# A change to a kernel

A Trainium2 kernel in raw Bass. Each change is traced through the code before it is run; then its result is given, and at the end why.

## The inputs

From the reference program:

~~~python
D_MODEL = 1024
BATCH = 1
SEQ = 2048
DEPTH = 1
DEC_BATCH = 8
DEC_SEQ = 1
PAST_LEN = 4096
PAGE_SIZE = 128
GLA_HEADS = 4
GLA_DV = D_MODEL // 2 // GLA_HEADS
GLA_DK = GLA_DV // 2
GLA_WIDTH = GLA_HEADS * GLA_DV
GLA_KWIDTH = GLA_HEADS * GLA_DK
GLA_RANK = 16
GLA_TAU = 16.0
GLA_CHUNK = 64
SWA_HEADS = 8
SWA_HD = 64
SWA_KV_HEADS = 2
SWA_GROUP = SWA_HEADS // SWA_KV_HEADS
SWA_WIDTH = SWA_HEADS * SWA_HD
SWA_KVWIDTH = SWA_KV_HEADS * SWA_HD
WINDOW = 128
MIX_WIDTH = GLA_WIDTH + SWA_WIDTH
EPS = 1e-6
NEG_INF = -1e30
SPLITS = (GLA_KWIDTH, GLA_KWIDTH, GLA_WIDTH, GLA_WIDTH, GLA_RANK,
          SWA_WIDTH, SWA_KVWIDTH, SWA_KVWIDTH, SWA_WIDTH)
IN_WIDTH = sum(SPLITS)
SPLIT_POINTS = [int(o) for o in np.cumsum(SPLITS)[:-1]]
kernel_name = "hymba_gla_swa_sink_step"
_drawn_inputs = setup_inputs
def setup_inputs(seed: int = 0) -> dict:
    key = jax.random.key(seed)
    ks = jax.random.split(key, 16)
    w_buf = min(WINDOW, PAST_LEN)
    f32 = jnp.float32
    return {
        "x_prompt": jax.random.normal(ks[0], (BATCH, SEQ, D_MODEL), f32),
        "x_sample": jax.random.normal(ks[1], (DEC_BATCH, DEC_SEQ, D_MODEL), f32),
        "state_gla": 0.5 * jax.random.normal(ks[2], (DEPTH, DEC_BATCH, GLA_HEADS, GLA_DK, GLA_DV), f32),
        "cache_win_k": jax.random.normal(ks[3], (DEPTH, DEC_BATCH, w_buf, SWA_KV_HEADS, SWA_HD), f32),
        "cache_win_v": jax.random.normal(ks[4], (DEPTH, DEC_BATCH, w_buf, SWA_KV_HEADS, SWA_HD), f32),
        "norm_in": 1.0 + 0.01 * jax.random.normal(ks[5], (DEPTH, D_MODEL), f32),
        "w_in": jax.random.normal(ks[6], (DEPTH, D_MODEL, IN_WIDTH), f32) * D_MODEL ** -0.5,
        "w_gate_up": jax.random.normal(ks[7], (DEPTH, GLA_RANK, GLA_KWIDTH), f32) * GLA_RANK ** -0.5,
        "b_gate": 0.1 * jax.random.normal(ks[8], (DEPTH, GLA_KWIDTH), f32),
        "gla_norm": 1.0 + 0.01 * jax.random.normal(ks[9], (DEPTH, GLA_DV), f32),
        "attn_sinks": 0.5 * jax.random.normal(ks[10], (DEPTH, SWA_HEADS), f32),
        "w_out": jax.random.normal(ks[11], (DEPTH, MIX_WIDTH, D_MODEL), f32) * MIX_WIDTH ** -0.5,
        "norm_f": 1.0 + 0.01 * jax.random.normal(ks[12], (D_MODEL,), f32),
    }
def setup_inputs(seed=0):
    import zlib
    import numpy as np
    out = dict(_drawn_inputs(seed))
    spreads = {}
    factors = {'norm_in': 3.645, 'gla_norm': 40.334, 'attn_sinks': 64.0, 'norm_f': 33.31}
    for name, (base, spread) in spreads.items():
        noise = np.random.default_rng([zlib.crc32(name.encode()), seed]).standard_normal(out[name].shape)
        drawn = base * np.exp(spread * noise) if base else spread * noise
        out[name] = __import__('jax').numpy.asarray(drawn.astype(out[name].dtype))
    for name, factor in factors.items():
        out[name] = (out[name] * factor).astype(out[name].dtype)
    return out
~~~

## The kernel

This version passes the check below. Parts that the changes do not touch are left out, as marked.

~~~python
from contextlib import ExitStack
import concourse.bass as bass
from concourse import mybir
F32 = mybir.dt.float32
F16 = mybir.dt.float16
BF16 = mybir.dt.bfloat16
I32 = mybir.dt.int32
ALU = mybir.AluOpType
ACT = mybir.ActivationFunctionType
AX = mybir.AxisListType
P = 128
D = 1024
DT = D // P
SEQ = 2048
NT = SEQ // P
NS = 8
EPS = 1e-6
TAU = 16.0
HG, DK, DV = 4, 64, 128
FT = HG * DK // P
KVH, GRP, HD = 2, 4, 64
RANK = 16
STACK = 64 + RANK
GROUPS = [("gqk", 512), ("sq", 512), ("sklow", 272), ("gv", 512), ("gg", 512), ("sg", 512)]
COL = {}
_c = 0
for _name, _n in GROUPS:
    COL[_name] = _c
    _c += _n
IN_W = _c
OUT_GROUPS = 2
NG = len(GROUPS) + OUT_GROUPS
# ... lines 33 to 44 left out
PREP = [2, 0, 1, 3, 4, 5, 6, 7]
# ... lines 46 to 67 left out
class Events:
    def __init__(self, sem, names):
        self.sem, self.names = sem, names
    def at(self, name, t):
        return t.n * len(self.names) + (self.names.index(name) + 1)
    def wait(self, eng, name, t):
        if not (t.static and t.off < 0):
            eng.wait_ge(self.sem, self.at(name, t))
class Ring:
    def __init__(self, banks, full, freed, filled):
        self.banks, self.full, self.freed = banks, full, freed
# ... lines 79 to 85 left out
    def bank(self, name, t):
        return self.banks[self.place[name, t.n] % 2]
    def wait_full(self, eng, name, t):
        eng.wait_ge(self.full, self.place[name, t.n] + 1)
    def wait_freed(self, eng, name, t):
        who, rank = self.release[name, t.n]
        eng.wait_ge(self.freed[who], rank)
# ... lines 93 to 99 left out
def bcast(ap, axis, n):
    ap = ap.unsqueeze(axis)
    shape = list(ap.shape)
    shape[axis] = n
    return ap.broadcast_to(shape)
def hymba_step_kernel(nc, xT_d, xq_d, xsT_d, xs_d, w_d, gin_d, gout_d, wgu_d, bg_d, sink_d, normf_d, normfT_d,
                      state_d, kcT_d, vc_d, sinks_s_d, ident_d, tri_d, lvl_d, leafscan_d, band_d, older_d, window_d,
                      y_d, ys_d, Sp_d, kp_d, vp_d, Ss_d, ksT_d, vs_d):
    with ExitStack() as ctx:
        def sb(name, shape, dt=F32):
            return ctx.enter_context(nc.sbuf_tensor(name, shape, dt))
        def sem(name):
            return ctx.enter_context(nc.semaphore(name))
        w_region = sb("w_in_hi_lo", [P, DT * IN_W])
        w_half = w_region[:, :].bitcast(F16).rearrange("p (s d c) -> p s d c", s=2, d=DT)
        w_hi, w_lo = w_half[:, 0], w_half[:, 1]
# ... lines 116 to 123 stand in the diff
        gk = sb("gla_k", [P, 2, FT, P])
        gv = sb("gla_v", [P, 2, HG * DV])
        q16 = sb("win_q_hi_lo", [P, 2, 2, GRP, P], F16)
        k16 = sb("win_k_hi_lo", [P, 2, 2, 2 * P], F16)
# ... lines 128 to 146 left out
        gates = part(D)
        PT = part(2 * 2 * 2 * P).bitcast(F16).rearrange("p (s m l h c) -> p s m l h c", s=2, m=2, l=2, h=2)
        assert at[0] == 4096
        EX = part(8 * FT * P).rearrange("p (s f c) -> p s f c", s=8, f=FT)
# ... lines 151 to 188 left out
        inv = sb("inv_scale", [P, NG])
# ... lines 190 to 196 left out
        isc = sb("row_unscale", [P, 2])
# ... lines 198 to 223 left out
        pj_filled = [(u, n, reader[u]) for u, n in (
            ("bc", 0), ("sklow", 0), ("bc", 1), ("gqk", 0), ("sq", 0), ("sklow", 1), ("gv", 0), ("gqk", 1), ("sq", 1),
            ("gv", 1), ("gg", 0), ("sg", 0), ("gg", 1), ("sg", 1), ("bc", 2), ("gqk", 2), ("bc", 3))]
        for n in range(1, NT - 1):
# ... lines 228 to 237 stand in the diff
                           "s0", "s1", "s2", "s3", "leaf0", "leaf1", "L1", "L2", "y0", "y1")
                        if on_pe(n) or u not in ("leaf0", "leaf1")])
        tr_filled = []
        for n in range(NT):
# ... lines 242 to 261 left out
        act_u = Events(sem("act_norm"), ["ssq", "ln", "exp", "hi"])
        dve_u = Events(sem("dve_norm"), ["ms", "n0", "n1", "rstd", "diag", "lo"])
        act_g = Events(sem("act_gla"), ["az", "ez", "l1", "leaf", "E"])
        dve_g = Events(sem("dve_gla"), ["mz", "la", "lc", "scan", "D", "leaf", "Q", "QF", "L16"])
        pool_g = Events(sem("pool_gla"), ["leaf", "D"])
        pool_w = Events(sem("pool_win"), ["gs"])
        win_kept = Events(sem("window_kept"), ["win"])
        dve_w = Events(sem("dve_win"), ["m0", "m1", "m2", "m3", "esi", "den", "rden"])
        act_w = Events(sem("act_win"), ["p0", "p1", "p2", "p3", "es"])
        act_q = Events(sem("act_query_hi"), ["qh"])
        dve_k = Events(sem("dve_key_hi"), ["kh", "gh"])
        act_p = Events(sem("act_probs_hi"), ["h0", "h1", "h2", "h3"])
        dve_p = Events(sem("dve_probs"), ["k0", "k1", "k2", "k3"])
        dve_v = Events(sem("dve_values"), ["vd", "vh", "vl"])
# ... lines 276 to 279 left out
        pe_pv = Events(sem("pe_pv"), ["pv0", "pv1", "pv2", "pv3"])
        pe_o = Events(sem("pe_gla_out"), ["o"])
        dve_o = Events(sem("dve_out"), ["sg", "amw", "oms", "on0", "on1", "orstd", "gg", "am", "amc", "rsc", "rscs", "gsc0",
                                        "gsc1", "isc"])
        dve_f = Events(sem("dve_final"), ["hms", "hn0", "hn1", "hr", "y"])
        act_o = Events(sem("act_out"), ["oss", "oln", "oexp", "hi0", "hi1", "hss", "hln", "hexp"])
        kT_in = sem("sample_keys_in")
# ... lines 287 to 300 stand in the diff
            return w_region[:, w_at[0] - n:w_at[0]]
        s_states_at = [xq[:, :].rearrange("p (b f c) -> p b f c", b=NS // 2, f=FT),
                       xT[:, :, :].rearrange("p d c -> p (d c)").rearrange("p (b f c) -> p b f c", b=NS // 2, f=FT)]
        s_early = u_hi[:, 1].rearrange("p d c -> p (d c)").bitcast(F32)
# ... lines 305 to 309 left out
        s_km = [m.rearrange("p (b c) -> p b c", b=2)[0:NS] for m in (
            u_lo[:, 1].rearrange("p d c -> p (d c)").bitcast(F32),
            q16[:, 0].rearrange("p l f c -> p (l f c)").bitcast(F32),
            wpart(2 * HG * DK), wpart(2 * HG * DK))]
        s_qs = wpart(NS * (NS * 8 + 8))
        s_p = wpart(P)[0:NS * 8]
        s_st = wpart(8)[0:NS * 8]
# ... lines 317 to 324 stand in the diff
        s_on = wpart(7 * NS * HG).rearrange("p (s c) -> p s c", s=7)
        s_am = wpart(6 * NS).rearrange("p (s b) -> p s b", s=6)
        s_hn = wpart(6 * NS).rearrange("p (s b) -> p s b", s=6)
        s_sink = sb("sample_sinks", [NS * 8, 2])
# ... lines 329 to 331 left out
        def after(eng, step):
            who, name = step.split("_")
            smp[who].wait(eng, name, Tile(0))
# ... lines 335 to 372 left out
        def _(sp):
            def load_xT(t):
                n = t.tokens
                if not (t.static and t.off < 1):
                    dve_u.wait(sp, "lo", t + -1)
# ... lines 378 to 494 left out
        def _(pe):
            def split_product(out, terms, start=True, stop=True):
                last = len(terms) - 1
                for i, (a_hi, a_lo, b_hi, b_lo) in enumerate(terms):
                    nc.tensor.matmul(out, a_hi, b_hi, start=start and i == 0, stop=False)
                    nc.tensor.matmul(out, a_hi, b_lo, start=False, stop=False)
                    mm = nc.tensor.matmul(out, a_lo, b_hi, start=False, stop=stop and i == last)
                return mm
# ... lines 503 to 508 left out
            def features(t, bank, at_, c0, ntile, step=P):
                n = t.tokens
                for f in range(ntile):
                    c = c0 + f * P
                    mm = split_product(bank[:, at_ + f * step:at_ + f * step + n],
                                       [(w_hi[:, d, c:c + P], w_lo[:, d, c:c + P],
                                         u_hi[:, t.p, d, 0:n], u_lo[:, t.p, d, 0:n]) for d in range(DT)])
                return mm
# ... lines 517 to 553 left out
            def proj(t, name, d1=DT, between={}):
# ... lines 555 to 670 left out
            def gla_out(t):
# ... lines 672 to 696 left out
            def turn_out(t, g):
# ... lines 698 to 705 left out
                tp.then_inc(tr.full, 1)
            def out_proj(t, g, d0=0, d1=DT):
# ... lines 708 to 722 left out
                if d1 == DT:
                    mm.then_inc(at_ring.full, 1)
            S = Tile(NT)
            def s_begin(name):
                pj.wait_free(pe, name, S)
                return pj.bank(name, S)
            def s_turn_low():
                bank = s_begin("low")
                pj.wait_freed(pe, "sklow", S)
                nc.tensor.transpose(bank[0:RANK, 0:NS], glow[:, :], ident[0:NS, 0:NS]).then_inc(pj.full, 1)
            def s_gate_up():
                bank = s_begin("z")
                pj.wait_freed(pe, "low", S)
                for f in range(FT):
                    mm = nc.tensor.matmul(bank[:, f * NS:f * NS + NS], wgu[0:RANK, f * P:f * P + P], glT[:, :],
                                          start=True, stop=True)
                mm.then_inc(pj.full, 1)
            def s_turn_keys():
# ... lines 741 to 744 left out
                tp.then_inc(pj.full, 1)
            def s_scores():
                bank = s_begin("sc")
                pj.wait_freed(pe, "sq", S)
                after(pe, "dve_kT")
                for b in range(NS):
                    mm = nc.tensor.matmul(bank[0:NS * 8, 0:P], s_qs[:, NS * 8 * b:NS * 8 * (b + 1)], s_kT[:, b, :],
                                          start=b == 0, stop=b == NS - 1)
                mm.then_inc(pj.full, 1)
            def s_outer(r):
                bank = s_begin(f"kv{r}")
                after(pe, f"pool_km{r}")
                pe.wait_ge(s_gv_taken, 1)
                for b in range(2):
                    for h in range(HG):
                        c, o = (2 * b + h // 2) * DV, DK * (h % 2)
                        mm = nc.tensor.matmul(bank[o:o + DK, c:c + DV], s_km[r][:, b, h * DK:h * DK + DK],
                                              gv[0:NS, S.p, h * DV:h * DV + DV], start=True, stop=True)
                mm.then_inc(pj.full, 1)
            def s_turn_probs():
                bank = s_begin("pT")
                after(pe, "dve_pn")
                nc.tensor.transpose(bank[:, 0:NS * 8], s_p, ident[0:NS * 8, 0:NS * 8]).then_inc(pj.full, 1)
            def s_values():
                bank = s_begin("pv")
                pj.wait_freed(pe, "pT", S)
                pe.wait_ge(v_in, 48)
# ... lines 772 to 782 stand in the diff
                mm = rows(S, accG, 0, COL["gv"], 512, d0, d1)
                if d1 == DT:
                    mm.then_inc(s_gv_full, 1)
            def s_gla_out(b0, b1):
                bank = pj.bank("o", S)
                if b0 == 0:
                    s_begin("o")
                    pj.wait_freed(pe, "kv3", S)
# ... lines 791 to 796 left out
                if b1 == NS:
                    mm.then_inc(pj.full, 1)
            def s_sum(name, step, src):
                bank = s_begin(name)
# ... lines 801 to 815 stand in the diff
                nc.tensor.matmul(accS[:, 0:2 * P], idle[:, 0:P], idle, start=True, stop=True)
            pe.wait_ge(ones_set, 1)
            gain_sum()
# ... lines 819 to 842 left out
            def body(t):
                nxt = t + 1
# ... lines 845 to 883 left out
                if early:
# ... lines 885 to 890 left out
                    out_proj(t, 0, 5)
                    out_proj(t, 1)
                    proj(t + 2, "gqk")
                    bc(t + 3)
# ... lines 895 to 956 stand in the diff
            def square_rows(t):
                n, s = t.tokens, xst[0:t.tokens, t.p]
                act.wait_ge(xq_in, (t.n + 1) * 16)
                nc.scalar.activation(xq[0:n, :], xq[0:n, :], ACT.Square, accum_out=s[:, 0:1]).then_inc(act_u.sem, 1)
            def norm_rows(t):
# ... lines 962 to 965 left out
                nc.scalar.activation(s[:, 3:4], s[:, 2:3], ACT.Exp, scale=-0.5).then_inc(act_u.sem, 1)
            def split_u(t):
# ... lines 968 to 971 left out
                nc.scalar.copy(u_hi[:, t.p, :, 0:n], xT[:, :, 0:n]).then_inc(act_u.sem, 1)
            def take_qk(t):
# ... lines 974 to 977 left out
                nc.scalar.activation(gk[:, t.p, :, 0:n], bank[:, 2:4, 0:n], ACT.Identity,
                                     scale=inv[:, 0:1]).then_inc(pj.freed["act"], 1)
            def take_sq(t):
                n = t.tokens
                pj.wait_full(act, "sq", t)
                bank = pj.bank("sq", t)[:, :].rearrange("p (f c) -> p f c", f=4)
                if t.sample:
# ... lines 985 to 990 left out
                    q.then_inc(pj.freed["act"], 1)
                else:
                    nc.scalar.activation(q16[:, t.p, 0], bank, ACT.Identity, scale=V_UNIT).then_inc(act_q.sem, 1)
            def take_gate(t, g):
# ... lines 995 to 1003 left out
                nc.scalar.activation(gates[0:n, g * 512:g * 512 + 512], pj.bank(name, t)[0:n, :], ACT.Silu,
                                     scale=inv[0:n, 4 + g:5 + g]).then_inc(pj.freed["act"], 1)
            def take_gv(t):
                pj.wait_full(act, "gv", t)
                nc.scalar.activation(gv[:, t.p, :], pj.bank("gv", t)[:, :], ACT.Identity, scale=inv[:, 3:4]
                                     ).then_inc(pj.freed["act"], 1)
            def take_low(t):
                tr.wait_full(act, "glT", t)
                nc.scalar.copy(glT16[:, :], tr.bank("glT", t).bitcast(F16)[0:STACK, 0:P]).then_inc(tr.freed["act"], 1)
            def first_take_low():
                act.wait_ge(low_turned, 1)
                nc.scalar.copy(glT16[:, :], accS[:, :].bitcast(F16)[0:STACK, 0:P]).then_inc(low_taken, 1)
            def log_gate(t):
# ... lines 1017 to 1022 left out
                nc.scalar.activation(EX[:, 1], EX[:, 1], ACT.Exp, scale=-1.0).then_inc(act_g.sem, 1)
# ... lines 1024 to 1042 left out
            def probs_hi(t, u):
# ... lines 1044 to 1048 left out
                nc.scalar.activation(PT[:, u % 2, 0, 0], tr.bank(f"pt{u}", t)[:, 0:2 * P].rearrange(
                    "p (h c) -> p h c", h=2), ACT.Identity, scale=P_TOP).then_inc(act_p.sem, 1)
# ... lines 1051 to 1059 left out
            def take_kst(t):
                tr.wait_full(act, "KST", t)
                nc.scalar.copy(KST[:, :], tr.bank("KST", t)[:, 0:2 * P]).then_inc(tr.freed["act"], 1)
            def head_norm(t):
# ... lines 1064 to 1072 left out
                nc.scalar.activation(ost[0:n, 3, :], ost[0:n, 2, :], ACT.Exp, scale=-0.5).then_inc(act_o.sem, 1)
            def take_out(t, g):
                n = t.tokens
                tr.wait_full(act, f"og{g}", t)
                bank = tr.bank(f"og{g}", t)[:, :].rearrange("p (f c) -> p f c", f=4)
                nc.scalar.copy(ogT_hi[:, 4 * g:4 * g + 4, 0:n], bank[:, :, 0:n]).then_inc(act_o.sem, 1)
            def split_out(t):
                dve_o.wait(act, "rscs", t)
# ... lines 1081 to 1089 left out
            def final_root(t):
# ... lines 1091 to 1094 left out
                nc.scalar.activation(hst[0:n, 3:4], hst[0:n, 2:3], ACT.Exp, scale=-0.5).then_inc(act_o.sem, 1)
            def hi_w(i):
# ... lines 1097 to 1099 left out
                src, hi = staged(i), w_slice(PREP[i], w_hi, wo_hi)
# ... lines 1101 to 1104 left out
            def s_step(out, x, fn, **kw):
                nc.scalar.activation(out, x, fn, **kw).then_inc(smp["act"].sem, 1)
            def s_take_gv():
                act.wait_ge(s_gv_full, 1)
                nc.scalar.activation(gv[0:NS, S.p, :], accG[0:NS, :], ACT.Identity, scale=inv[0:NS, 3:4]
                                     ).then_inc(s_gv_taken, 1)
            def s_take_kt():
                pj.wait_full(act, "kt", S)
                nc.scalar.copy(s_kt, pj.bank("kt", S)[0:NS, 0:HG * DK]).then_inc(pj.freed["act"], 1)
            def s_take_kv():
                pj.wait_full(act, "sklow", S)
                bank = pj.bank("sklow", S)
                nc.scalar.activation(glow[:, :], bank[0:NS, 2 * P:2 * P + RANK], ACT.Identity, scale=inv[0:NS, 2:3])
                nc.scalar.activation(s_knew[:, :], bank[:, 0:NS], ACT.Identity, scale=inv[:, 2:3])
                nc.scalar.activation(s_vnew, bank[0:NS, P:2 * P], ACT.Identity, scale=inv[0:NS, 2:3]
                                     ).then_inc(pj.freed["act"], 1)
            def s_low():
# ... lines 1122 to 1132 stand in the diff
                s_step(s_z[:, 1], s_z[:, 0], ACT.Abs)
                after(act, "act_az")
                s_step(s_z[:, 1], s_z[:, 1], ACT.Exp, scale=-1.0)
                after(act, "act_ez")
                s_step(s_z[:, 1], s_z[:, 1], ACT.Ln, bias=1.0)
# ... lines 1138 to 1140 left out
            def s_probs():
                after(act, "dve_nm")
                s_step(s_st[:, 3:4], s_sink[:, 0:1], ACT.Exp, bias=s_st[:, 1:2])
                nc.scalar.activation(s_p, pj.bank("sc", S)[0:NS * 8, 0:P], ACT.Exp, bias=s_st[:, 1:2],
                                     accum_out=s_st[:, 4:5]).then_inc(pj.freed["act"], 1)
# ... lines 1146 to 1173 left out
            def body(t):
                nxt = t + 1
# ... lines 1176 to 1228 left out
                    final_square(t)
                    take_qk(t + 2)
                else:
                    take_qk(t + 2)
# ... lines 1233 to 1264 stand in the diff
            s_rsqrt(s_hn[:, 1, :], s_hn[:, 2, :], s_hn[:, 3, :], "hs", ["hln"])
        @block.vector
        def _(dve):
            V = nc.vector
# ... lines 1269 to 1277 left out
            def mean_square(t):
                s = xst[0:t.tokens, t.p]
                act_u.wait(dve, "ssq", t)
                V.tensor_scalar(s[:, 1:2], s[:, 0:1], 1.0 / D, EPS, ALU.mult, ALU.add).then_inc(dve_u.sem, 1)
# ... lines 1282 to 1288 left out
            def scale_u(t):
# ... lines 1290 to 1295 left out
                u.then_inc(pj.freed["dve"], 1)
            def split_u(t):
                n = t.tokens
                act_u.wait(dve, "hi", t)
                V.tensor_tensor(u_lo[:, t.p, :, 0:n], xT[:, :, 0:n], u_hi[:, t.p, :, 0:n],
                                ALU.subtract).then_inc(dve_u.sem, 1)
            def take_kv(t):
                pj.wait_full(dve, "sklow", t)
# ... lines 1304 to 1310 left out
                low = bank[:, 2 * P:2 * P + RANK]
                V.tensor_scalar(g[:, 0:RANK], low, V_UNIT, None, ALU.mult).then_inc(dve_k.sem, 1)
# ... lines 1313 to 1317 left out
                V.scalar_tensor_tensor(out=g[:, 32:32 + RANK], in0=low, scalar=V_UNIT, in1=g[:, 0:RANK],
                                       op0=ALU.mult, op1=ALU.subtract).then_inc(pj.freed["dve"], 1)
            def split_v(t):
                v = v16[:, t.p]
                pj.wait_freed(dve, "sklow", t)
# ... lines 1323 to 1329 left out
            def take_sq(t):
                act_q.wait(dve, "qh", t)
                V.scalar_tensor_tensor(out=q16[:, t.p, 1], in0=pj.bank("sq", t)[:, :].rearrange(
                    "p (f c) -> p f c", f=GRP), scalar=V_UNIT, in1=q16[:, t.p, 0], op0=ALU.mult, op1=ALU.subtract
                                       ).then_inc(pj.freed["dve"], 1)
# ... lines 1335 to 1351 left out
            def sums(t):
# ... lines 1353 to 1358 left out
                for f in range(FT):
                    V.tensor_tensor_scan(bsum[:, f, :], leafscan[:, 0, :], EX[:, 2, f, :], 0.0, ALU.mult, ALU.add)
                    sc = V.tensor_tensor_scan(lsum[:, f, :], leafscan[:, 1, :], EX[:, 3, f, :], 0.0, ALU.mult, ALU.add)
# ... lines 1362 to 1367 left out
            def factors(t):
# ... lines 1369 to 1479 left out
            def gate_gla(t):
# ... lines 1481 to 1485 left out
                for h in range(HG):
                    g = gates[0:n, h * DV:h * DV + DV]
                    gg = V.scalar_tensor_tensor(out=g, in0=accG[0:n, h * DV:h * DV + DV], scalar=o[:, 5, h:h + 1],
# ... lines 1489 to 1520 left out
            def residual(t, groups=range(OUT_GROUPS)):
                n = t.tokens
                dve.wait_ge(xres_in, (t.n + 1) * 16)
                dve_o.wait(dve, "isc", t)
                for g in groups:
                    at_ring.wait_full(dve, f"y{g}", t)
                    x = xres[0:n, g * 512:g * 512 + 512]
                    V.scalar_tensor_tensor(out=x, in0=at_ring.bank(f"y{g}", t)[0:n, :], scalar=isc[0:n, g:g + 1],
                                           in1=x, op0=ALU.mult, op1=ALU.add).then_inc(at_ring.freed["dve"], 1)
            def final_mean(t):
                h = hst[0:t.tokens]
                act_o.wait(dve, "hss", t)
                V.tensor_scalar(h[:, 1:2], h[:, 0:1], 1.0 / D, EPS, ALU.mult, ALU.add).then_inc(dve_f.sem, 1)
# ... lines 1534 to 1540 left out
            def gain_squares():
                V.tensor_tensor(gsq[:, :], gin[:, :], gin[:, :], ALU.mult).then_inc(gain_dve, 1)
                dve.wait_ge(gain_dve, 1)
                V.tensor_reduce(gcol[:, 0:1], gsq[:, :], AX.X, ALU.add).then_inc(gain, 1)
            def power_steps(total, col, done, n0):
                half_exp, unscale, scale = (col[:, k:k + 1].bitcast(I32) for k in (1, 2, 3))
                V.tensor_scalar(half_exp, total.bitcast(I32), 24, None, ALU.logical_shift_right).then_inc(done, 1)
                dve.wait_ge(done, n0 + 1)
                V.tensor_scalar(scale, half_exp, -EXP_ONE, 189 * EXP_ONE, ALU.mult, ALU.add)
                V.tensor_scalar(unscale, half_exp, EXP_ONE, 65 * EXP_ONE, ALU.mult, ALU.add).then_inc(done, 1)
                dve.wait_ge(done, n0 + 2)
# ... lines 1552 to 1579 left out
            def lo_w(i, half):
                dve.wait_ge(w_hi_done, 2 * i + half + 1)
                d = slice(4 * half, 4 * half + 4)
                lo = V.scalar_tensor_tensor(out=w_slice(PREP[i], w_lo, wo_lo)[:, d], in0=staged(i)[:, d],
                                            scalar=half_scale(i, half), in1=w_slice(PREP[i], w_hi, wo_hi)[:, d],
                                            op0=ALU.mult, op1=ALU.subtract)
                if half:
                    lo.then_inc(w_lo_done, 1)
            S = Tile(NT)
            def s_done(ins):
                ins.then_inc(smp["dve"].sem, 1)
            def s_freed(ins):
                ins.then_inc(pj.freed["dve"], 1)
            def s_take_z():
                pj.wait_full(dve, "z", S)
                for f in range(FT):
                    z = V.tensor_scalar(s_z[:, 0, f, :], pj.bank("z", S)[:, f * NS:f * NS + NS], bg[:, f:f + 1], None,
                                        ALU.add)
# ... lines 1598 to 1603 stand in the diff
            def s_window():
                dve.wait_ge(kT_in, 16)
                pj.wait_freed(dve, "sklow", S)
                s_done(V.tensor_copy(s_kT[:, :, P - 1:P], s_knew[:, :].unsqueeze(2)))
            def s_row_max():
                pj.wait_full(dve, "sc", S)
                after(dve, "dve_ns")
                s_done(V.tensor_reduce(s_st[:, 0:1], pj.bank("sc", S)[0:NS * 8, 0:P], AX.X, ALU.max, negate=True))
                after(dve, "dve_mx")
                s_done(V.tensor_scalar(s_st[:, 1:2], s_st[:, 0:1], s_sink[:, 1:2], None, ALU.min))
            def s_normalise():
                pj.wait_freed(dve, "sc", S)
                s_done(V.tensor_tensor(s_st[:, 5:6], s_st[:, 4:5], s_st[:, 3:4], ALU.add))
                after(dve, "dve_den")
                s_done(V.reciprocal(s_st[:, 6:7], s_st[:, 5:6]))
                after(dve, "dve_rden")
                s_done(V.tensor_scalar(s_p, s_p, s_st[:, 6:7], None, ALU.mult))
            def s_states(r):
                after(dve, "pool_sa")
                pj.wait_full(dve, f"kv{r}", S)
                s = s_states_at[r // 2][:, 2 * (r % 2):2 * (r % 2) + 2].rearrange("p b f c -> p (b f c)")
                s_freed(V.tensor_tensor(s, s, pj.bank(f"kv{r}", S)[:, :], ALU.add))
            def s_take_probs():
# ... lines 1627 to 1633 stand in the diff
                    g = V.tensor_tensor(s_og[r:r + HD, 4:8, :], pj.bank("pv", S)[r:r + HD, 0:8 * NS].rearrange(
                        "p (b h) -> p h b", b=NS)[:, GRP * h:GRP * h + GRP, :], s_gates[r:r + HD, 4:8, :], ALU.mult)
                s_freed(g)
            def s_squares():
                pj.wait_full(dve, "o", S)
                o = pj.bank("o", S)[:, 0:NS * HG]
                s_freed(V.tensor_copy(s_on[:, 6, :], o))
                pj.wait_freed(dve, "o", S)
                s_done(V.tensor_tensor(s_on[:, 0, :], s_on[:, 6, :], s_on[:, 6, :], ALU.mult))
            def s_mean_squares():
                pj.wait_full(dve, "ss", S)
                s_freed(V.tensor_scalar(s_on[:, 1, :], pj.bank("ss", S)[:, 0:NS * HG], 1.0 / DV, EPS, ALU.mult,
                                        ALU.add))
# ... lines 1647 to 1654 left out
            def s_split_out():
                after(dve, "dve_gg")
                pj.wait_freed(dve, "pv", S)
# ... lines 1658 to 1670 left out
                s_done(V.tensor_tensor(s_ogl, s_og, s_ogh, ALU.subtract))
                s_done(V.tensor_scalar(s_am[:, 5, :], s_am[:, 2, :], 1.0 / O_TOP, None, ALU.mult))
            def s_residual():
# ... lines 1674 to 1682 stand in the diff
                    s_done(V.scalar_tensor_tensor(out=s_y[:, k], in0=s_y[:, k],
                                                  scalar=inv[:, len(GROUPS) + g:len(GROUPS) + g + 1], in1=s_x[:, k],
                                                  op0=ALU.mult, op1=ALU.add))
# ... lines 1686 to 1689 left out
                pj.wait_full(dve, "hs", S)
                s_freed(V.tensor_scalar(s_hn[:, 1, :], pj.bank("hs", S)[:, 0:NS], 1.0 / D, EPS, ALU.mult, ALU.add))
# ... lines 1692 to 1767 left out
            def body(t):
                nxt = t + 1
# ... lines 1770 to 1821 left out
                if early:
                    scale_u(t + 2)
                    split_u(t + 2)
                    factors(nxt)
                    residual(t)
                    mean_square(t + 3)
                    norm_x(t + 3)
# ... lines 1829 to 1836 stand in the diff
                    if t.n + 3 <= NT:
                        norm_x(t + 3)
                        scale_u(t + 3)
                    residual(t, [1])
            iterations(dve, body)
            t = Tile(NT - 1)
            dve.wait_ge(s_sink_in, 16 * NS)
            s_done(V.tensor_scalar(s_sink[:, 1:2], s_sink[:, 0:1], -1.0, None, ALU.mult))
# ... lines 1845 to 1888 stand in the diff
            s_final_norm()
        @block.gpsimd
        def _(pool):
            G = nc.gpsimd
# ... lines 1893 to 1901 left out
            def gates_over_sums(t):
                dve_w.wait(pool, "rden", t)
                pj.wait_freed(pool, "sg", t)
                g = gates[:, 512:1024].rearrange("p (h c) -> p h c", h=8)
                G.tensor_tensor(g, g, bcast(wst[:, 5, :], 2, HD), ALU.mult).then_inc(pool_w.sem, 1)
            def split_gate_weight():
# ... lines 1908 to 1910 left out
                for r in (0, 32, 64):
                    hi = G.tensor_scalar(wgu16[r:r + RANK, :], wgu[r:r + RANK, :], zcol[r:r + RANK, 4:5], None, ALU.mult)
                hi.then_inc(z_split, 1)
                w = wgu[64:STACK, :]
                G.tensor_scalar(w, w, zcol[64:STACK, 4:5], None, ALU.mult).then_inc(z_split, 1)
                pool.wait_ge(z_split, 2)
                G.tensor_tensor(wgu16[64:STACK, :], w, wgu16[64:STACK, :], ALU.subtract).then_inc(z_split, 1)
            split_gate_weight()
            pool.wait_ge(w_lo_done, NG)
            G.memset(QE, 0.0).then_inc(init, 1)
# ... lines 1921 to 1925 left out
            def s_step(ins):
                ins.then_inc(smp["pool"].sem, 1)
# ... lines 1928 to 1930 left out
            S = Tile(NT)
            pj.wait_freed(pool, "gqk", S)
            s_step(G.memset(s_q2, 0.0))
            for h, ready in enumerate(("q2z", "q2a")):
# ... lines 1935 to 1943 stand in the diff
            pool_w.wait(pool, "gs", Tile(NT - 1))
            after(pool, "act_a")
            pool.wait_ge(state_in, 32)
# ... lines 1947 to 1957 stand in the diff
                                   ).then_inc(smp["pool"].sem, 1)
def _columns():
    import numpy as np
    heads = np.concatenate([np.arange(HD) + HD * (GRP * kv + f) for f in range(GRP) for kv in range(KVH)])
    gq, gk, gv, gg, low, sq, sk, sv, sg = np.split(
# ... lines 1963 to 2037 left out
~~~

## The check

Each version is built for the chip and then run in the instruction-level simulator with its race detector on. The run must end, and the outputs must be finite and agree with the reference within bounds. A version can fail by a data race, a semaphore race, a deadlock, NaN or inf, wrong values, a read of memory that it has not written, or a refusal by the build. The simulator fills memory that was never written with NaN and refuses most reads of bytes that still belong to an earlier tile.

## Change 1, to the kernel above

~~~diff
--- before.py
+++ after.py
@@ -116,8 +116,8 @@
         wo_hi = sb("w_out_hi", [P, DT, D], F16)
         wo_lo = sb("w_out_lo", [P, DT, D], F16)
         xT = sb("xT", [P, DT, P])
-        u_hi = sb("u_hi", [P, 2, DT, P], F16)
-        u_lo = sb("u_lo", [P, 2, DT, P], F16)
+        u_both = sb("u_hi_lo", [P, 2, 2, DT, P], F16)
+        u_hi, u_lo = u_both[:, 0], u_both[:, 1]
         xq = sb("x_rows", [P, D])
         og_rows = xq[:, :].bitcast(F16).rearrange("p (l c) -> p l c", l=2)
         gq = sb("gla_q", [P, 2, FT, P])
@@ -228,10 +228,9 @@
             pj_filled += [(u, n + ahead, reader[u]) for u, ahead in (
                 ("sq", 1), ("sklow", 1), ("gv", 1), ("gg", 1), ("sg", 1), ("gqk", 2), ("bc", 3)) if n + ahead <= NT]
         pj_filled += [(u, NT, who) for u, who in (
-            ("kt", "act"), ("sklow", "act"), ("low", "act"), ("z", "dve"),
-            ("gates", "act"), ("sq", "act"), ("kv0", "dve"), ("kv1", "dve"), ("sc", "act"),
-            ("kv2", "dve"), ("pT", "dve"), ("kv3", "dve"), ("o", "dve"), ("pv", "dve"), ("ss", "dve"),
-            ("y", "dve"), ("hs", "dve"))]
+            ("sklow", "act"), ("gates", "dve"), ("sq", "act"), ("kt", "act"), ("low", "act"), ("z", "dve"),
+            ("sc", "act"), ("kv0", "dve"), ("kv1", "dve"), ("pT", "dve"), ("kv2", "dve"), ("kv3", "dve"),
+            ("pv", "dve"), ("o", "dve"), ("ss", "dve"), ("y", "dve"), ("hs", "dve"))]
         pj = Ring(banks[0:2], sem("proj_full"), {"act": sem("proj_freed_act"), "dve": sem("proj_freed_dve")}, pj_filled)
         at_ring = Ring(banks[2:4], sem("attn_full"), {"dve": sem("attn_freed_dve")},
                        [(u, n, "dve") for n in range(NT) for u in (
@@ -287,14 +286,15 @@
         v_in = sem("sample_values_in")
         state_in = sem("sample_state_in")
         s_sink_in = sem("sample_sinks_in")
+        s_gates_done = sem("sample_gates_done")
         s_gv_full = sem("sample_values_summed")
         s_gv_taken = sem("sample_values_taken")
         sx_in = sem("sample_x_in")
         smp = {"act": Events(sem("sample_act"), ["az", "ez", "l1", "a", "es", "oln", "oexp", "hln", "hexp"]),
                "dve": Events(sem("sample_dve"), [
-                   "ns", "mz", "la", "kT", "mx", "nm", "den", "rden", "pn", "sq", "n0", "n1", "rstd", "on", "gg", "am", "amc", "rsc", "rscs", "og", "hi", "lo",
-                   "isc", "h0", "h1", "hsq", "hsum", "hn0", "hn1", "hr", "hn", "out"]),
-               "pool": Events(sem("sample_pool"), ["q2z", "q2a", "q2", "km0", "km1", "sa0", "sa", "qsz", "km2", "km3", "am"])}
+                   "ns", "graw", "kT", "mz", "la", "mx", "nm", "den", "rden", "pn", "sq", "n0", "n1", "rstd", "on", "gg", "am", "amc", "rsc", "rscs", "og", "hi", "lo",
+                   "isc", "ysc", "h0", "h1", "hsq", "hsum", "hn0", "hn1", "hr", "hn", "out"]),
+               "pool": Events(sem("sample_pool"), ["q2z", "q2a", "q2", "qsz", "km0", "km1", "sa0", "sa", "km2", "km3", "am"])}
         w_at = [0]
         def wpart(n):
             w_at[0] += n
@@ -317,8 +317,9 @@
         s_pT = wpart(NS * 8).rearrange("p (b h) -> p b h", b=NS)
         s_gates = wpart(DT * NS).rearrange("p (d b) -> p d b", d=DT)
         s_og = wpart(DT * NS).rearrange("p (d b) -> p d b", d=DT)
-        s_ogh = wpart(DT * NS // 2).bitcast(F16).rearrange("p (d b) -> p d b", d=DT)
-        s_ogl = wpart(DT * NS // 2).bitcast(F16).rearrange("p (d b) -> p d b", d=DT)
+        s_og16 = wpart(DT * NS).bitcast(F16).rearrange("p (d l b) -> p d l b", d=DT, l=2)
+        s_ogh, s_ogl = s_og16[:, :, 0], s_og16[:, :, 1]
+        s_graw = wpart(DT * NS).rearrange("p (d b) -> p d b", d=DT)
         s_x = wpart(DT * NS).rearrange("p (d b) -> p d b", d=DT)
         s_y = wpart(DT * NS).rearrange("p (d b) -> p d b", d=DT)
         s_h2 = wpart(DT * NS).rearrange("p (d b) -> p d b", d=DT)
@@ -772,11 +773,43 @@
                 for b in range(NS):
                     mm = nc.tensor.matmul(bank[:, 8 * b:8 * b + 8], s_v[:, b, :], s_pT[:, b, :], start=True, stop=True)
                 mm.then_inc(pj.full, 1)
+            def stacked(out, terms):
+                last = len(terms) - 1
+                both = out.rearrange("p (l b) -> p l b", l=2)
+                for i, (a_hi, a_lo, b) in enumerate(terms):
+                    if i < last:
+                        nc.tensor.matmul(both, a_hi, b, start=i == 0, stop=False)
+                    nc.tensor.matmul(out[:, 0:NS], a_lo, b[:, 0], start=False, stop=False)
+                    if i == last:
+                        mm = nc.tensor.matmul(both, a_hi, b, start=False, stop=True)
+                return mm
             def s_gates(f0, f1):
                 bank = s_begin("gates") if f0 == 0 else pj.bank("gates", S)
-                mm = features(S, bank, f0 * NS, COL["gg"] + f0 * P, f1 - f0, step=NS)
+                for f in range(f0, f1):
+                    c = COL["gg"] + f * P
+                    mm = stacked(bank[:, f * 2 * NS:(f + 1) * 2 * NS],
+                                 [(w_hi[:, d, c:c + P], w_lo[:, d, c:c + P], u_both[:, :, S.p, d, 0:NS])
+                                  for d in range(DT)])
                 if f1 == DT:
                     mm.then_inc(pj.full, 1)
+            def s_sq(f):
+                bank = s_begin("sq") if f == 0 else pj.bank("sq", S)
+                mm = features(S, bank, f * P, COL["sq"] + f * P, 1)
+                if f == GRP - 1:
+                    mm.then_inc(pj.full, 1)
+            def sample_projections(t):
+                proj(S, "sklow")
+                s_gv(0, 4)
+                for d in range(DT):
+                    out_proj(t, 0, d, d + 1)
+                    if d % 2 == 0:
+                        s_gates(d, d + 2)
+                    else:
+                        s_gv(4 + d // 2, 5 + d // 2)
+                for d in range(DT):
+                    out_proj(t, 1, d, d + 1)
+                    if d % 2 == 0:
+                        s_sq(d // 2)
             def s_gv(d0, d1):
                 if d0 == 0:
                     dve_o.wait(pe, "gg", S + -2)
@@ -801,15 +834,17 @@
                 after(pe, step)
                 nc.tensor.matmul(bank[:, 0:src.shape[1]], ones[:, :].broadcast_to([P, P]), src, start=True, stop=True
                                  ).then_inc(pj.full, 1)
-            def s_out_proj():
-                bank = s_begin("y")
-                after(pe, "dve_lo")
-                for k in range(DT):
+            def s_out_proj(k0, k1):
+                bank = pj.bank("y", S)
+                if k0 == 0:
+                    s_begin("y")
+                    after(pe, "dve_lo")
+                for k in range(k0, k1):
                     c = k * P
-                    mm = split_product(bank[:, k * NS:k * NS + NS],
-                                       [(wo_hi[:, f, c:c + P], wo_lo[:, f, c:c + P], s_ogh[:, f, :], s_ogl[:, f, :])
-                                        for f in range(DT)])
-                mm.then_inc(pj.full, 1)
+                    mm = stacked(bank[:, k * 2 * NS:(k + 1) * 2 * NS],
+                                 [(wo_hi[:, f, c:c + P], wo_lo[:, f, c:c + P], s_og16[:, f]) for f in range(DT)])
+                if k1 == DT:
+                    mm.then_inc(pj.full, 1)
             pe.wait_ge(zeros_set, 1)
             idle = vf[:, 1, :].bitcast(BF16)
             for _ in range(WARM_UP):
@@ -895,62 +930,49 @@
                 else:
                     proj(nxt, "sg")
                     proj(t + 2, "gqk")
-                    out_proj(t, 0)
-                    out_proj(t, 1, 0, 6)
                     if t.n + 3 <= NT:
+                        out_proj(t, 0)
+                        out_proj(t, 1, 0, 5)
                         bc(t + 3)
-                    out_proj(t, 1, 6)
+                        out_proj(t, 1, 5)
+                    else:
+                        sample_projections(t)
             iterations(pe, body)
             t = Tile(NT - 1)
             scores(t, 0)
             s_turn_keys()
-            proj(S, "sklow")
-            s_gv(0, 2)
+            s_turn_low()
+            s_gate_up()
             turn_probs(t, 0)
             turn_probs(t, 1)
             scores(t, 1)
-            s_turn_low()
-            s_gv(2, 4)
-            s_gate_up()
-            s_gates(0, 2)
-            s_gv(4, 5)
+            s_scores()
             values(t, 0)
             values(t, 1)
-            s_gates(2, 4)
-            s_gv(5, 6)
             leaf_scores(t)
-            s_gates(4, 6)
-            s_gv(6, 7)
             turn_probs(t, 2)
             turn_probs(t, 3)
-            s_gates(6, 8)
-            s_gv(7, 8)
+            s_outer(0)
+            s_outer(1)
             level_scores(t, "L1", 0)
             level_scores(t, "L2", 2)
+            s_turn_probs()
             values(t, 2)
             values(t, 3)
             turn_keys(t)
-            proj(S, "sq")
             gla_out(t)
-            s_outer(0)
-            s_outer(1)
-            s_scores()
+            s_outer(2)
+            s_outer(3)
+            s_values()
+            s_gla_out(0, 8)
             turn_out(t, 0)
             turn_out(t, 1)
-            s_outer(2)
-            out_proj(t, 0, 0, 3)
-            s_turn_probs()
-            out_proj(t, 0, 3, 4)
-            s_outer(3)
+            s_sum("ss", "dve_sq", s_on[:, 0, :])
             state_update(t)
-            for k in range(4):
-                out_proj(t, 0, 4 + k, 5 + k)
-                s_gla_out(2 * k, 2 * k + 2)
-            s_values()
-            out_proj(t, 1, 0, 3)
-            s_sum("ss", "dve_sq", s_on[:, 0, :])
-            out_proj(t, 1, 3)
-            s_out_proj()
+            out_proj(t, 0)
+            for k in range(DT):
+                s_out_proj(k, k + 1)
+                out_proj(t, 1, k, k + 1)
             s_sum("hs", "dve_hsum", s_hn[:, 0, :])
         @block.scalar
         def _(act):
@@ -1122,11 +1144,10 @@
                 pj.wait_full(act, "low", S)
                 nc.scalar.copy(glT[:, :], pj.bank("low", S)[0:RANK, 0:NS]).then_inc(pj.freed["act"], 1)
             def s_take_gates():
-                pj.wait_full(act, "gates", S)
-                bank = pj.bank("gates", S)[:, 0:DT * NS].rearrange("p (d b) -> p d b", d=DT)
-                nc.scalar.activation(s_gates[:, 0:4], bank[:, 0:4], ACT.Silu, scale=inv[:, 4:5])
-                nc.scalar.activation(s_gates[:, 4:8], bank[:, 4:8], ACT.Silu, scale=inv[:, 5:6]
-                                     ).then_inc(pj.freed["act"], 1)
+                after(act, "dve_graw")
+                nc.scalar.activation(s_gates[:, 0:4], s_graw[:, 0:4], ACT.Silu, scale=inv[:, 4:5])
+                nc.scalar.activation(s_gates[:, 4:8], s_graw[:, 4:8], ACT.Silu, scale=inv[:, 5:6]
+                                     ).then_inc(s_gates_done, 1)
                 nc.scalar.preload_act_table_set(LOG_EXP_SET)
             def s_log_gate():
                 pj.wait_freed(act, "z", S)
@@ -1233,32 +1254,33 @@
                     if t.n + 3 <= NT:
                         square_rows(t + 3)
                         norm_rows(t + 3)
+                    else:
+                        s_take_kv()
+                        s_take_gv()
+                        take_sq(S)
                     final_square(t)
             iterations(act, body)
             t = Tile(NT - 1)
             s_take_kt()
+            s_low()
             probs(t, 0)
             probs(t, 1)
-            s_take_kv()
             final_root(t + -1)
             probs_hi(t, 0)
             probs_hi(t, 1)
-            s_low()
+            s_log_gate()
             probs(t, 2)
             probs(t, 3)
             sink_term(t)
-            s_log_gate()
             s_decay()
             probs_hi(t, 2)
             probs_hi(t, 3)
-            s_take_gv()
-            s_take_gates()
+            s_probs()
             take_kst(t)
-            take_sq(S)
             head_norm(t)
             take_out(t, 0)
             take_out(t, 1)
-            s_probs()
+            s_take_gates()
             s_rsqrt(s_on[:, 1, :], s_on[:, 2, :], s_on[:, 3, :], "ss", ["oln"])
             final_square(t)
             final_root(t)
@@ -1598,6 +1620,13 @@
                 s_freed(z)
                 pj.wait_freed(dve, "z", S)
                 s_done(V.tensor_scalar(s_z[:, 2], s_z[:, 0], 0.0, None, ALU.min))
+            def s_sum_gates():
+                pj.wait_full(dve, "sq", S)
+                pj.wait_full(dve, "gates", S)
+                s_done(V.tensor_reduce(s_graw, pj.bank("gates", S)[:, 0:2 * DT * NS].rearrange(
+                    "p (d l b) -> p d b l", d=DT, l=2), AX.X, ALU.add))
+                after(dve, "dve_graw")
+                s_freed(V.tensor_copy(s_h2, s_graw))
             def s_log_decay():
                 after(dve, "act_l1")
                 s_done(V.tensor_tensor(s_z[:, 3], s_z[:, 2], s_z[:, 1], ALU.subtract))
@@ -1627,7 +1656,7 @@
                 pj.wait_full(dve, "pT", S)
                 s_freed(V.tensor_copy(s_pT, pj.bank("pT", S)[:, 0:8 * NS].rearrange("p (b h) -> p b h", b=NS)))
             def s_gate_window():
-                pj.wait_freed(dve, "gates", S)
+                dve.wait_ge(s_gates_done, 1)
                 pj.wait_full(dve, "pv", S)
                 for h in range(KVH):
                     r = h * HD
@@ -1674,9 +1703,11 @@
                 pj.wait_full(dve, "y", S)
                 dve.wait_ge(sx_in, 16)
                 after(dve, "dve_isc")
-                s_freed(V.tensor_tensor(s_y, pj.bank("y", S)[:, 0:DT * NS].rearrange("p (d b) -> p d b", d=DT),
-                                        bcast(s_am[:, 5, :], 1, DT), ALU.mult))
+                s_freed(V.tensor_reduce(s_y, pj.bank("y", S)[:, 0:2 * DT * NS].rearrange(
+                    "p (d l b) -> p d b l", d=DT, l=2), AX.X, ALU.add))
                 pj.wait_freed(dve, "y", S)
+                s_done(V.tensor_tensor(s_y, s_y, bcast(s_am[:, 5, :], 1, DT), ALU.mult))
+                after(dve, "dve_ysc")
                 half = DT // OUT_GROUPS
                 for g in range(OUT_GROUPS):
                     k = slice(g * half, g * half + half)
@@ -1829,8 +1860,7 @@
                     scale_u(t + 3)
                 else:
                     split_v(nxt)
-                    if t.n != NT - 2:
-                        factors(nxt)
+                    factors(nxt)
                     if t.n + 3 <= NT:
                         mean_square(t + 3)
                     residual(t, [0])
@@ -1845,44 +1875,43 @@
             row_max(t, 0)
             row_max(t, 1)
             final_mean(t + -1)
-            factors(t)
+            s_sum_gates()
+            s_window()
             take_pt(t, 0)
             take_pt(t, 1)
             row_max(t, 2)
             row_max(t, 3)
+            s_take_z()
             sink_steps(t)
-            s_take_z()
             assemble_leaves(t)
+            s_log_decay()
             denominators(t)
-            s_log_decay()
+            s_row_max()
             take_pt(t, 2)
             take_pt(t, 3)
+            s_normalise()
             assemble_levels(t)
             final_scale(t + -1)
             gate_window(t)
             mean_heads(t)
-            s_window()
             s_states(0)
+            s_states(1)
+            s_take_probs()
             gate_gla(t)
             scale_rows(t)
-            s_states(1)
-            s_row_max()
+            s_states(2)
+            s_states(3)
+            s_gate_window()
             take_out(t, 0)
             take_out(t, 1)
-            s_normalise()
-            s_states(2)
-            s_take_probs()
-            s_states(3)
+            s_squares()
+            s_mean_squares()
             update_state(t)
             V.tensor_scalar(vdiff[:, :], vf[:, t.p, :], inv[:, 2:3], 1.0 / V_UNIT, ALU.mult, ALU.mult
                             ).then_inc(v_last, 1)
-            s_squares()
-            s_gate_window()
-            residual(t, [0])
-            s_mean_squares()
             s_gate_gla()
             s_split_out()
-            residual(t, [1])
+            residual(t)
             final_mean(t)
             final_scale(t)
             s_residual()
@@ -1935,9 +1964,12 @@
                 r = h * DK
                 after(pool, f"pool_{ready}")
                 s_step(G.tensor_copy(s_q2[r:r + DK, :, :, h], gq[r:r + DK, S.p, :, 0:NS]))
+            after(pool, "pool_q2")
+            pj.wait_full(pool, "sq", S)
+            s_step(G.memset(s_qs, 0.0))
             pj.wait_freed(pool, "kt", S)
             for r in range(2):
-                after(pool, ("pool_q2", "pool_km0")[r])
+                after(pool, ("pool_qsz", "pool_km0")[r])
                 mask_keys(r)
             after(pool, "pool_km1")
             gates_over_sums(Tile(NT - 1))
@@ -1947,11 +1979,8 @@
             for i, s in enumerate(s_states_at):
                 a = s_z[:, 4, :, NS // 2 * i:NS // 2 * (i + 1)].rearrange("p f b -> p b f")
                 s_step(G.tensor_tensor(s, s, bcast(a, 3, DV), ALU.mult))
-            after(pool, "pool_sa")
-            pj.wait_full(pool, "sq", S)
-            s_step(G.memset(s_qs, 0.0))
             for r in range(2, 4):
-                after(pool, ("pool_qsz", "pool_km2")[r - 2])
+                after(pool, ("pool_sa", "pool_km2")[r - 2])
                 mask_keys(r)
             after(pool, "dve_am")
             G.partition_all_reduce(s_am[:, 1, :], s_am[:, 0, :], P, bass.bass_isa.ReduceOp.max
~~~

### Trace

1. Hunks in order.
 - Buffers: `u_both` [P,2,2,DT,P] F16, with `u_hi`, `u_lo` as views.
 - `pj_filled` tail: new order; `gates` is now freed by dve.
 - New semaphore `s_gates_done`; new events `graw`, `ysc`; `kT` and `qsz` moved.
 - Sample parts: `s_og16` interleaves hi and lo; `s_graw` adds 64 columns.
 - PE helpers: `stacked`, `s_sq`, `sample_projections`, `s_out_proj(k0, k1)`.
 - PE body and tail: sample projections move into iteration 14; tail reordered.
 - ACT: `s_take_gates` reads `s_graw`; `s_take_kv`, `s_take_gv`, `take_sq(S)` move into iteration 14; tail reordered.
 - DVE: `s_sum_gates`, reduced `s_residual`, `factors(nxt)` always in the body; tail reordered.
 - Pool: the `s_qs` memset moves before `mask_keys(0)`.

2. Shapes of `stacked`. For gates, `both` is [P,2,8] and `u_both[:, :, S.p, d, 0:NS]` is [P,2,8]. Columns 0:8 receive hi·hi and lo·hi, columns 8:16 receive hi·lo. The first matmul carries `start` over all 16 columns, and each f finishes before the next begins, so a later clear of the bank's bits loses no partial sum. Data use 8·16 = 128 columns, inside 512. The reduction over `"p (d l b) -> p d b l"` gives [P,8,8], matching `s_graw`. The output projection has the same shape through `s_og16[:, f]`.

3. Do the overlays destroy live weights? `wpart` takes columns of `w_region` from 0, where `w_hi` lies. The last read of it is `s_sq(3)`, at d = 6 of the second loop. `s_graw` is written after `pj.wait_full(dve, "sq", S)`, `s_qs` after `pj.wait_full(pool, "sq", S)`, and `s_gates` after `dve_graw`. Those three are closed. `s_km[2]` and `s_km[3]` follow `pool_sa`, later in the pool's order.

4. Does iteration 14 stall? Relative places in pj: sklow 0, gates 1, sq 2, kt 3, low 4, z 5, sc 6, kv0 7, kv1 8, pT 9, kv2 10, kv3 11, pv 12, o 13, ss 14, y 15, hs 16. Gates needs gqk of S freed, and ACT runs `take_qk(t + 2)` before `s_take_kv`. Sq needs sklow freed by `s_take_kv`, which precedes `take_sq(S)`. `s_gv(7, 8)` is reached at d = 7 and raises `s_gv_full`. The sample branch of `take_sq` is left out; if it waits on `pool_qsz`, the pool needs only the gqk release and sq full there. No printed cycle exists.

5. Ranks of releases. The dve list is gates, z, kv0, kv1, pT, kv2, kv3, pv, o, ss, y, hs. DVE runs `s_sum_gates`, `s_take_z`, `s_states(0)`, `s_states(1)`, `s_take_probs`, `s_states(2)`, `s_states(3)`, `s_gate_window`, `s_squares`, `s_mean_squares`, `s_residual`, then hs: the same order. ACT's sklow, sq, kt, low, sc also agree. The event lists match too: graw, kT, mz, la, mx on DVE, and q2, qsz, km0, km1, sa0, sa, km2, km3 on the pool.

6. Head of the tail. kt needs gates freed. `s_sum_gates` stands after `row_max(t, 0)` and `row_max(t, 1)`, whose scores PE issues before `s_turn_keys`. Then low needs sq freed, and z needs kt and low freed by ACT's first two tail calls. sc (place 6) needs low freed. kv0 needs z freed by `s_take_z`. kv1 needs sc freed by `s_probs`, which follows `probs_hi(t, 3)`, and PE has already issued `turn_probs(t, 3)`. PE can reach `s_turn_probs()`.

7. pT is place 9, so it shares the bank of place 7, kv0. `s_begin` does `pj.wait_free(pe, name, S)`. That method's body is left out, but the ring has two banks (`self.place[name, t.n] % 2`), and pT may not overwrite kv0 before its reader. The release of kv0 is the `s_freed` inside `s_states(0)`.
 Where does DVE run it? The tail reads `assemble_levels(t)`, `final_scale(t + -1)`, `gate_window(t)`, `mean_heads(t)`, `s_states(0)`. So DVE must pass `gate_window(15)` and `mean_heads(15)` first.

8. What do those two need from PE? Their bodies are left out, so their roles come from printed names. Window outputs are signalled by `pe_pv` with `pv0` to `pv3`, and `gate_window` is the call that uses the window result on the gates, which `gates_over_sums` has already scaled. `mean_heads` sits between ACT's `oss` and the chain in `head_norm` (`ost[..., 2, :]` then `Exp` with scale -0.5). `oss` is the square sum of the GLA output in `accG`, made by `gla_out`.
 PE's new order is `level_scores(t, "L2", 2)`, `s_turn_probs()`, `values(t, 2)`, `values(t, 3)`, `turn_keys(t)`, `gla_out(t)`. Both products for tile 15 are issued after `s_turn_probs()`.

9. The circle in full: PE waits in `s_turn_probs` for kv0's release; DVE gives it only after `gate_window(15)` and `mean_heads(15)`; these need `values(15, 3)` and `gla_out(15)`; PE issues both after `s_turn_probs`. PE waits on its own queue in program order, and the Trainium skill says that only weight loads are pulled ahead of matmuls there, so nothing later passes the wait.
 Can an earlier signal satisfy it? Ranks count up, and kv0 is the first dve release after z; z's increment is one short. Could tile 14's values serve `gate_window(15)`? The event value `t.n * len(self.names) + ...` is per tile, so no.
 In the old order, `gla_out(t)` and both `values` preceded `s_outer(0)` and `s_turn_probs`, so the same DVE order was harmless.

10. Remaining places. `s_gate_window` waits for `s_gates_done`, raised after ACT's `take_out(t, 1)`; PE's `turn_out` calls need DVE's earlier `scale_rows`, and no second circle shows. `s_window` now waits for `kT_in` before `final_scale(t + -1)`; the SP loads are left out, so that stays open. `s_h2` as a dummy target is rewritten only much later. `s_residual` waits for `y` freed and `ysc` before each dependent use.

11. Ranking. The arithmetic and the overlays hold in the printed lines. The circle of step 9 depends on no timing: it is reached on every schedule, before any sample output is made. The only softness is the unseen bodies of `gate_window` and `mean_heads`, either of which alone closes the circle. The forecast is that the run stops with PE waiting for kv0 and DVE waiting for tile 15's window or GLA output.

Verdict before the run: it deadlocks (chance of passing: 6 in 100).

### Result

The version failed with a data race.

~~~text
RaceCondition: Single-core race (core 0)
READ(u_hi_lo) without proper synchronization with prior op WRITE(u_hi_lo) which is DVE instruction #2122, but this READ is only synchronized with DVE instructions through #2121.
Prior Instruction I-14453 : DVE TensorScalarPtr wait:S[proj_freed_dve]>=51 out=[dt.float32@u_hi_lo_set+800:[[2048, 128], [1, 16]]] in=[dt.float32@u_hi_lo_set+768:[[2048, 128], [1, 16]], 0] op0=AluOpType.min reverse0=False op1=AluOpType.bypass reverse1=False apply_transpose=False is_tensor_scalar_addr=False is_scalar_tensor_tensor=False is_tensor_tensor_scan=False negate_second_output=False  update:S[sample_dve]++1
Current Instruction I-14461 : DVE TensorTensor wait:S[sample_act]>=3 out=[dt.float32@u_hi_lo_set+816:[[2048, 128], [1, 16]]] in=[dt.float32@u_hi_lo_set+800:[[2048, 128], [1, 16]], dt.float32@u_hi_lo_set+784:[[2048, 128], [1, 16]]] op=AluOpType.subtract  update:S[sample_dve]++1
~~~

## Trying a fix

The prior write, #2122, is the `min` that closes `s_take_z`: it waits for `proj_freed_dve` at 51, writes `s_z[:, 2]` at +800 and raises `mz`. The current read is the subtract in `s_log_decay`, whose `sample_act` wait for 3 is `act_l1`. ACT's chain starts from z's release, so it vouches only through #2121. Formerly `denominators(t)` stood between them and likely supplied a later DVE wait; the change moved `s_log_decay` before it. The repair waits for `dve_mz`, at the read itself. A separate ordering slip stands in the printed PE tail: `s_turn_probs` needs kv0's bank, released after `gate_window(t)` and `mean_heads(t)`, which likely need the later `values` and `gla_out`. It moves after `gla_out(t)`, keeping the ring order.

~~~diff
--- before.py
+++ after.py
@@ -957,9 +957,9 @@
             level_scores(t, "L1", 0)
             level_scores(t, "L2", 2)
-            s_turn_probs()
             values(t, 2)
             values(t, 3)
             turn_keys(t)
             gla_out(t)
+            s_turn_probs()
             s_outer(2)
             s_outer(3)
@@ -1629,4 +1629,5 @@
                 s_freed(V.tensor_copy(s_h2, s_graw))
             def s_log_decay():
+                after(dve, "dve_mz")
                 after(dve, "act_l1")
                 s_done(V.tensor_tensor(s_z[:, 3], s_z[:, 2], s_z[:, 1], ALU.subtract))
~~~

The `mz` wait counts ns, graw, kT and mz, all raised earlier in DVE order, so it orders the write without a cycle. With `s_turn_probs` after `gla_out(t)`, DVE can reach `s_states(0)` and free kv0; pT still precedes kv2 and kv3. No space or count changes. The remaining risk is another hidden race or a left-out load wait in the reordered tail, since the run stopped before most of it. Chance of passing: 66 in 100.

The patched version passed the check.

The pass confirms both edits together. It confirms the `dve_mz` wait as the cure for the reported race: the message came from that read alone. The place at the read is not forced: a wait for `dve_mz` anywhere in DVE's order between the `min` and the subtract would order them as well. The move of `s_turn_probs()` was not tested alone, so the circle stays likely; its cause rests on the left-out bodies of `gate_window` and `mean_heads`, and `denominators` was likewise a guess. The move gives up issuing that transpose ahead of `values(t, 2)`. The patched version was not run on a chip.

## Why change 1 failed

The deciding rule is in the message and the Trainium skill's VectorE page: program order does not make a same-engine read-after-write safe. ACT's signal covers only what ACT waited for, z's release, and that is attached to the instruction before the `min`. Before the change the two lines were the same, and `denominators(t)`, whose body is left out, likely waited on a later DVE result.

That page also measured one intervening DVE op as removing the stale read, and `sink_steps` and `assemble_leaves` stand between, so chip harm is unclear and not run.

The trace in hindsight. No step visited `s_log_decay`. Step 1 reduced the DVE tail to "tail reordered", and step 5 checked only that ranks and event names agree in order; neither asked whether the read had relied on a wait in `denominators(t)`. Printed code showed that `s_log_decay` does not cover its own read: `after(dve, "act_l1")` is its only wait, `s_freed(z)` precedes `s_done(...)` of the `min`, and ACT starts from z's release. Whether `sink_steps` or `assemble_leaves` covered it lay in left-out lines; the message shows that they did not.

The forecast of step 11 and the verdict, that the run stops in a deadlock, were wrong: `s_log_decay()` stands well before `s_states(0)` in DVE's order, so the race is reported sooner.

The circle of step 9 is likely real, though no run showed it: pT shares kv0's bank, and `s_turn_probs()` preceded `values` and `gla_out`. The patched version does not have it, because PE issues those calls for tile 15 before it waits for kv0's release.

To carry over. When a VectorE call moves ahead of another, check each operand written by VectorE itself for an explicit drain, or for a wait that covers that write, by its own increment or that of a later VectorE compute instruction; a wait on another engine covers VectorE only as far as the increment that engine waited for, here one instruction too early.
